# A change to a kernel

A Trainium2 kernel in raw Bass. Each change is traced through the code before it is run; then its result is given, and at the end why.

## The inputs

From the reference program:

~~~python
D_MODEL = 1024
BATCH = 1
SEQ = 1024
DEPTH = 1
DEC_BATCH = 8
DEC_SEQ = 1
PAST_LEN = 4096
PAGE_SIZE = 128
D_CONV = 512
CONV_W = 3
N_HEADS = 8
Q_LORA = 384
KV_LORA = 256
NOPE_DIM = 64
ROPE_DIM = 32
V_DIM = 64
QK_DIM = NOPE_DIM + ROPE_DIM
ROPE_BASE = 10000.0
ATTN_SCALE = QK_DIM ** -0.5
Q_BLOCK = 128
N_GROUPS = 4
EXP_PER_GROUP = 8
N_EXPERTS = N_GROUPS * EXP_PER_GROUP
TOP_K = 2
D_EXPERT = 512
MOE_BLOCK = 128
DN_ALPHA = (2 * DEPTH) ** 0.25
DN_BETA = (8 * DEPTH) ** -0.25
LN_EPS = 1e-5
RMS_EPS = 1e-6
_IN_SPLITS = (D_CONV, 2 * D_CONV, 3 * D_CONV, 3 * D_CONV + Q_LORA,
              3 * D_CONV + Q_LORA + KV_LORA, 3 * D_CONV + Q_LORA + KV_LORA + ROPE_DIM,
              3 * D_CONV + Q_LORA + KV_LORA + ROPE_DIM + D_MODEL)
IN_COLS = 3 * D_CONV + Q_LORA + KV_LORA + ROPE_DIM + 2 * D_MODEL
kernel_name = 'hybrid_conv_mla_hmoe_step'
~~~

The reference program's inputs, by name, type and shape:

~~~text
x_prompt: float32 [1, 1024, 1024]
x_sample: float32 [8, 1, 1024]
cache_ckv: float32 [1, 320, 128, 256]
cache_krope: float32 [1, 320, 128, 32]
state_conv: float32 [1, 8, 2, 512]
page_table: int32 [8, 32]
w_in: float32 [1, 1024, 4256]
conv_w: float32 [1, 3, 512]
q_norm_g: float32 [1, 384]
w_uq: float32 [1, 384, 768]
kv_norm_g: float32 [1, 256]
w_uk: float32 [1, 256, 8, 64]
w_uv: float32 [1, 256, 8, 64]
w_br_conv: float32 [1, 512, 1024]
w_br_attn: float32 [1, 512, 1024]
w_o: float32 [1, 1024, 1024]
ln1_g: float32 [1, 1024]
ln1_b: float32 [1, 1024]
router_w_group: float32 [1, 1024, 4]
router_b_group: float32 [1, 4]
router_w_expert: float32 [1, 1024, 32]
router_b_expert: float32 [1, 32]
w_gate: float32 [1, 32, 1024, 512]
w_up: float32 [1, 32, 1024, 512]
w_down: float32 [1, 32, 512, 1024]
ln2_g: float32 [1, 1024]
ln2_b: float32 [1, 1024]
~~~

## The kernel

This version passes the check below. Parts that the changes do not touch are left out, as marked.

~~~python
from contextlib import ExitStack
import numpy as np
import concourse.bass as bass
from concourse import mybir
F32 = mybir.dt.float32
I32 = mybir.dt.int32
U32 = mybir.dt.uint32
ALU = mybir.AluOpType
ACT = mybir.ActivationFunctionType
AX_X = mybir.AxisListType.X
ds = bass.ds
P = 128
D = 1024
SEQ = 1024
NS = 8
T = SEQ + NS
NT = SEQ // P + 1
KD = D // P
DC = 512
NH = 8
QL_ = 384
CL = 256
NOPE, ROPE, VD = 64, 32, 64
QK = NOPE + ROPE
SCALE = QK ** -0.5
PAGE = 128
NPG = 32
RT = 8
NLD = NPG // RT
# ... lines 30 to 36 left out
NOVER = (2 * T - 1) // P
NBLK = NE + NOVER
SP3 = T // 3
NEG = -1e30
C_B, C_C, C_H = 0, DC, 2 * DC
C_Q = 3 * DC
C_KV = C_Q + QL_
C_KR = C_KV + CL
C_GC = C_KR + ROPE
C_GA = C_GC + D
def rows_of(t):
    return P if t < NT - 1 else NS
class Chain:
    def __init__(self, eng, sem):
        self.eng, self.sem, self.base, self.n = eng, sem, 0, 0
    def link(self, ins):
        self.n += 1
        ins.then_inc(self.sem, 1)
        self.eng.wait_ge(self.sem, self.base + self.n)
    def enter(self, i, per):
        self.base0, self.per, self.n0 = self.base + self.n, per, 0
        self.base, self.n = self.base0 + i * per, 0
    def leave(self, turns):
        assert self.n == self.per, (self.n, self.per)
        self.base, self.n = self.base0 + turns * self.per, 0
def build(nc, a):
    ctx = ExitStack()
    with ctx:
        def sem(name):
            return ctx.enter_context(nc.semaphore(name))
        arena = ctx.enter_context(nc.sbuf_tensor("arena", [P, 53200], F32))
        psum = ctx.enter_context(nc.psum_tensor("psum", [P, 8, 512], F32))
        ctx.enter_context(nc.allow_non_contiguous_dma(reason="small vectors laid out over partitions"))
        def at(off, *shape):
            n = int(np.prod(shape))
            v = arena[:, off:off + n]
            if len(shape) == 2:
                v = v.rearrange("p (a b) -> p a b", b=shape[1])
            if len(shape) == 3:
                v = v.rearrange("p (a b c) -> p a b c", b=shape[1], c=shape[2])
            return v
# ... lines 78 to 85 left out
        Z0, Z1, Z2, Z3, Z4, END = 0, 9216, 17472, 25664, 50240, 53200
        HALF_W = Z3 + 3 * KD * FE
        xT = at(Z0, KD, T)
# ... lines 89 to 97 left out
        oT = z(4, T)
        wring = z(6, KD, P)
        ckv_off = z.o
        ckvT = z(2, T)
# ... lines 102 to 104 left out
        cqT = z(3, T)
        cosT = z(T)
        sinT = z(T)
# ... lines 108 to 129 stand in the diff
        krt_s = wring[:, 3, :, :].rearrange("p (a g) c -> p a (g c)", a=2)
        s_prob = at(kr_off, NKG * P)
        z = Zone(free3 + CL + ROPE, Z4)
        o_part = [z(CL) for _ in range(NS - 2)]
# ... lines 134 to 176 left out
        oh_row = z(2 * NT, P)
        oh_blk, oh_w = z(2 * NT, NBLK), z(2 * NT, NBLK)
# ... lines 179 to 186 left out
        ident = z(P)
# ... lines 188 to 190 left out
        mask = z(P)
# ... lines 192 to 194 left out
        st_nat = z(DC)
# ... lines 196 to 203 left out
        w_uv = z(2, NH * VD)
        cache_idx = z(NS * NLD)
        q_bd = z(4, 2, NS)
        q_lat = z(2, NS, NH)
# ... lines 208 to 216 stand in the diff
        egroup = z(NE)
        r_bias = z(NG + NE)
# ... lines 219 to 229 left out
        blk_tok, w_slot = z(NBLK), z(NBLK)
# ... lines 231 to 237 left out
        w_ld = [sem(f"w_ld{i}") for i in range(6)]
        proj_done = sem("proj_done")
# ... lines 240 to 247 left out
        nat_ev = sem("nat_ev")
        NAT_OUT = [32 * ((NT - q + 1) // 2) for q in range(2)]
# ... lines 250 to 270 stand in the diff
        kt_done, kt_act, kt_dve = sem("kt_done"), sem("kt_act"), sem("kt_dve")
        krt_done, krt_act = sem("krt_done"), sem("krt_act")
# ... lines 273 to 279 left out
        wconv_ld = [sem(f"wconv_ld{i}") for i in range(3)]
        cfill_done, c_act, cu_dve = sem("cfill_done"), sem("c_act"), sem("cu_dve")
        gate_ld, GATE_BASE = w_ld, (16, 16, 48, 16)
# ... lines 283 to 297 left out
        ow_ld, ox_ld, ov_out = sem("ow_ld"), sem("ox_ld"), sem("ov_out")
        wt_rdy, ws_done, ws_dve = sem("wt_rdy"), sem("ws_done"), sem("ws_dve")
# ... lines 300 to 319 stand in the diff
        def slot_of_fill(m):
# ... lines 321 to 333 left out
        NPRE, SUM_KV, SUM_Q = 8, 3, 7
        third = lambda v: v.rearrange("p (b n) -> p b n", n=SP3)
# ... lines 336 to 338 left out
        def _(sp):
# ... lines 340 to 347 left out
            def load_w(slot, col, n=P, at_=0):
                sp.dma_start(wring[:, slot, :, at_:at_ + n], w_in[:, :, col:col + n]).then_inc(w_ld[slot], 16)
# ... lines 350 to 355 left out
            load_w(2, C_KR, 16, ROPE + 16)
            for j in range(3):
                load_w(3 + j, C_Q + j * P)
            sp.dma_start(a["new_conv_sample"][0, :, 0, :], a["state_conv"][0, :, 1, :]).then_inc(pass_out, 16)
# ... lines 360 to 380 stand in the diff
                if t < NT - 1:
                    o1, o2 = a["new_ckv_prompt"][0, 0, t * P:t * P + r, :], a["new_krope_prompt"][0, 0, t * P:t * P + r, :]
                else:
# ... lines 384 to 410 stand in the diff
                for g, w in enumerate((w_bc, w_ba)):
                    sp.dma_start(wring[:, 2 * par + g, 0:4, :], w[:, :, ds(j * P, P)]).then_inc(wgate_ld[2 * par + g], 16)
                    sp.dma_start(gate_in[:, 2 * par + g, :], gates[ds(j, 1), g, :, :].rearrange("a p n -> (a p) n")).then_inc(gate_ld[2 * par + g], 16)
            for q in range(2):
                sp.wait_ge(gate_out[q], 16 * NH)
            sp.wait_ge(cfill_done, 12)
# ... lines 417 to 441 left out
            def weights(e):
                one = lambda n: a[n][0, ds(e, 1)].rearrange("o (p k) n -> p (o k) n", p=P)
# ... lines 444 to 493 left out
        def _(pool):
# ... lines 495 to 516 left out
            pool.dma_start(pt_i.bitcast(I32), a["page_table"].rearrange("b (g q) -> q (b g)", q=RT)).then_inc(idx_i, 16)
# ... lines 518 to 520 left out
            RW = P // RT
            pool.affine_select(out=sel, in_=sel, compare_op=ALU.is_ge, fill=0.0, base=0, pattern=[[1, P]], channel_multiplier=-RW).then_inc(pool_sel, 1)
# ... lines 523 to 529 stand in the diff
                for g in range(NLD):
                    off = bass.IndirectOffsetOnAxis(ap=cache_idx[:, b * NLD + g:b * NLD + g + 1].bitcast(U32), axis=0)
# ... lines 532 to 541 stand in the diff
                load_cache(b)
            pool.wait_ge(small_left, OUT_LEFT)
            pool.wait_ge(ue_out, 32)
            pool.wait_ge(m_dve, KD)
# ... lines 546 to 549 left out
            def gather_block(blk, par, loaded):
                off = bass.IndirectOffsetOnAxis(ap=blk_tok[:, blk:blk + 1].bitcast(U32), axis=0)
                pool.indirect_dma_start(xg[:, par, :], None, h_rows, off, bounds_check=T - 1, oob_is_err=False).then_inc(loaded, 16)
# ... lines 553 to 591 left out
        def _(pe):
            mm = nc.tensor.matmul
# ... lines 594 to 619 left out
            for n in range(NPRE):
# ... lines 621 to 624 left out
                else:
                    slot = n if n < SUM_KV else n - 1
# ... lines 627 to 641 left out
            for t in range(NT):
                r = rows_of(t)
                if t < NQ:
                    if t >= 2:
                        pe.wait_ge(v_act, t - 1)
# ... lines 647 to 651 left out
                for c in range(2):
                    nc.tensor.transpose(psum[0:r, 6 + t % 2, c * P:(c + 1) * P], ckvT[:, c, t * P:t * P + r], ident)
                nc.tensor.transpose(psum[0:r, 6 + t % 2, CL:CL + ROPE], krT[0:ROPE, t * P:t * P + r],
                                    ident[0:ROPE, 0:ROPE]).then_inc(nat_done, 1)
            pe.wait_ge(nat_ev, NT)
# ... lines 657 to 734 stand in the diff
                    i, rest = divmod(m, 3 * 3 * KD)
                    u, kb = divmod(rest, 3 * KD)
                    k, t = divmod(kb, 3)
                    if kb == 0:
                        pe.wait_ge(wconv_ld[u], 16 * i + 16)
                        if u == 1:
                            pe.wait_ge(c_act, i + 1)
                        elif 2 * i + u > 0:
                            pe.wait_ge(cu_dve, 2 * i + u // 2)
                    ins = mm(psum[:, FB + t, 0:SP3], wring[:, u, k, :], xT[:, k, t * SP3:(t + 1) * SP3], start=(k == 0), stop=(k == KD - 1))
# ... lines 745 to 752 stand in the diff
            ins.then_inc(small_pe, 1)
            fill(8)
            pe.wait_ge(small_left, WT_LEFT)
            pe.wait_ge(qs_dve, NH)
# ... lines 757 to 761 left out
            fill(8)
            pe.wait_ge(small_left, PROD_LEFT)
            for c, r in ((0, P), (1, P), (2, ROPE)):
# ... lines 765 to 772 stand in the diff
                    pe.wait_ge(kn_ld[par][G], 32 * (b // 2) + 32)
# ... lines 774 to 864 left out
            for h in range(NH):
                for c in range(2):
                    ins = mm(psum[0:VD, 6, h * NS:(h + 1) * NS], w_uv[:, c, h * VD:(h + 1) * VD], o_lat[:, c, :, h], start=(c == 0), stop=(c == 1))
            ins.then_inc(small_pe, 1)
            pe.wait_ge(cu_dve, 8)
            for j in range(4):
# ... lines 871 to 876 stand in the diff
                    j = 2 * i + par
                    for g, (src, free) in enumerate(((convT, yc_dve), (oT, ya_dve))):
                        pe.wait_ge(wgate_ld[2 * par + g], 16 * (NH // 2) + 16 * i + 16)
# ... lines 880 to 935 left out
            def down(w, par):
                for k in range(4):
# ... lines 938 to 943 stand in the diff
                pe.wait_ge(te_dve, e + 1)
# ... lines 945 to 952 left out
                if not first:
                    pe.wait_ge(we_ld[1 - par][2], 16 * (half + par - 1) + 16)
                    pe.wait_ge(th_act, e)
# ... lines 956 to 970 stand in the diff
            with pe.Fori(0, NE // 2 - 1) as i:
# ... lines 972 to 997 left out
        def _(act):
# ... lines 999 to 1003 left out
            for k, dsts in enumerate((((0, ckvT[:, 0, :]), (1, ckvT[:, 1, :])), ((4, cqT[:, 0, :]), (5, cqT[:, 1, :]), (6, cqT[:, 2, :])))):
                for n, dst in dsts:
                    act.wait_ge(proj_done, n + 1)
                    nc.scalar.copy(third(dst), bset(n % 2)).then_inc(setev[n % 2], 1)
                act.wait_ge(setev[1], (SUM_KV, SUM_Q)[k] // 2 + 1)
                nc.scalar.activation(rs[:, k, :], rs[:, k, :], ACT.Sqrt).then_inc(std_ready, 1)
            for t in range(NT):
# ... lines 1011 to 1052 stand in the diff
                for i in conv_due(b, k, 0):
                    act.wait_ge(cfill_done, 3 * i + 1)
                    nc.scalar.copy(third(u_sb[:, 2:2 + T]), fill_ps()).then_inc(c_act, 1)
            def keys_left(b, g):
                act.wait_ge(kt_done, NKG * b + g + 1)
                nc.scalar.copy(kt_s[g // 2 % 2][:, 0, g % 2, :, :], psum[:, 0, :].rearrange("p (r n) -> p r n", n=P)).then_inc(kt_act, 1)
            def rope_turned(b, half):
                act.wait_ge(krt_done, 2 * b + half + 1)
                nc.scalar.copy(krt_s[:, half, :], psum[:, 5, :]).then_inc(krt_act, 1)
            def exp_scores(b):
                act.wait_ge(smax_dve, b + 1)
                nc.scalar.activation(s_prob, psum[:, 6:8, :].rearrange("p b n -> p (b n)"), ACT.Exp, bias=s_neg[:, b:b + 1], scale=SCALE,
                                     accum_out=s_sum[:, b:b + 1]).then_inc(sp_act, 1)
# ... lines 1066 to 1182 left out
        def _(dve):
            chain = Chain(dve, dve_chain)
# ... lines 1185 to 1201 left out
            for k, (xs, g, n, width, at_step) in enumerate(((ckvT, kvg, 2, CL, SUM_KV), (cqT, qg, 3, QL_, SUM_Q))):
                if k == 1:
# ... lines 1204 to 1211 left out
                    for c in range(3):
                        if c == 2:
                            dve.wait_ge(idx_done, 1)
                            nc.vector.tensor_scalar(cache_idx.bitcast(I32), psum[:, 7, 0:NS * NLD], float(P // RT), row_f, ALU.mult, ALU.add).then_inc(idx_ready, 1)
                        dve.wait_ge(setev[c % 2], (4 + c) // 2 + 1)
                        tt(sq[:, 2 + c, :], cqT[:, c, :], cqT[:, c, :], ALU.mult).then_inc(sq_ready, 1)
                dve.wait_ge(proj_done, at_step + 1)
                nc.vector.tensor_scalar(third(rs[:, k, :]), bset(1), 1.0 / width, RMS_EPS, ALU.mult, ALU.add).then_inc(setev[1], 1)
# ... lines 1220 to 1225 left out
                ins.then_inc(norm_ready, 1)
            for par in range(2):
# ... lines 1228 to 1234 stand in the diff
                nc.vector.tensor_copy(q_bd[NOPE * par:NOPE * (par + 1), ds(pair, 1), par, :].rearrange("p a b -> p (a b)"), q[0:NOPE, SEQ:T])
                dve.wait_ge(q_dve, h + 1)
# ... lines 1237 to 1273 stand in the diff
            link(nc.vector.tensor_copy(wukT[:, 0:2, :], psum[:, 5, :].rearrange("p (i n) -> p i n", n=CL)))
            nc.vector.tensor_copy(wukT[:, 2:4, :], psum[:, 6, :].rearrange("p (i n) -> p i n", n=CL)).then_inc(small_left, 1)
# ... lines 1276 to 1283 left out
            tt(s_self[0:ROPE, 2, :].rearrange("p (b h) -> p b h", h=NH), q_rot[0:ROPE, :, 0, :],
               krT[0:ROPE, SEQ:T].rearrange("p (b o) -> p b o", o=1).broadcast_to([ROPE, NS, NH]), ALU.mult).then_inc(small_left, 1)
# ... lines 1286 to 1511 left out
            def down_right(e, par, reuse=True):
# ... lines 1513 to 1515 left out
                ts(yo[:, par, 512:D], psum[:, 6, :], w_slot[:, ds(e, 1)], None, ALU.mult).then_inc(y_dve, 1)
            def dve_expert(e, par, reuse=True):
                dve.wait_ge(th_done, e - 1)
# ... lines 1519 to 1529 stand in the diff
            down_right(0, 0, reuse=False)
            dve_expert(2, 0, reuse=False)
            with dve.Fori(1, NE // 2 - 1) as i:
# ... lines 1533 to 1598 left out
~~~

## The check

Each version is built for the chip and then run in the instruction-level simulator with its race detector on. The run must end, and the outputs must be finite and agree with the reference within bounds. A version can fail by a data race, a semaphore race, a deadlock, NaN or inf, wrong values, a read of memory that it has not written, or a refusal by the build. The simulator fills memory that was never written with NaN and refuses most reads of bytes that still belong to an earlier tile. The race detector takes semaphore waits and drains, with what follows from them, as order. Queue order serves between TensorE's matmuls and transposes, except in the row-tile case below; on another engine it does not order a compute instruction's write after an earlier compute instruction's read, whatever the distance. It also counts as data races, when nothing orders them, two engines on one PSUM bank and 32-partition quadrant, reads included; two matmuls from different row tiles of one tiling mode into one bank and quadrant; and two Pool instructions in which different Q7 cores both read or both write the same 16 partitions, the cores being counted from each operand's start partition. A wait on an engine's compute instruction covers its earlier compute instructions. Most reads of SBUF or PSUM bytes last written under another tensor's name are refused, padding included.

## Change 1, to the kernel above

~~~diff
--- before.py
+++ after.py
@@ -108,22 +108,21 @@
         free3 = z.o
         nat = z(2, CL + ROPE)
         z = Zone(Z1, Z2)
-        v_sb = z(SEQ // P, NH, VD + 1)
-        o_nat = z(SEQ // P, NH * VD)
+        v_sb = z(SEQ // P, NH, VD)
+        gate_st = [z(T), at(free3 + 2 * (CL + ROPE), T)]
+        qT = z(2, T)
         z = Zone(Z2, Z3)
-        prob = z(SEQ)
-        probT = z(SEQ // P, P)
+        rec_all = at(Z2, 4, SEQ)
+        prob = z(2, SEQ)
+        probT = z(2, SEQ // P, P)
         kT = z(2, SEQ)
-        qT = z(2, T)
-        wuq = z(3, P)
-        wuk = z(2, NOPE)
-        gate_st0 = z(T)
-        gate_st = [gate_st0, at(free3 + 2 * (CL + ROPE), T)]
+        wuq = [z(3, P) for _ in range(2)]
+        wuk = z(2, P)
         ring45 = wring[:, 4:6, :, :].rearrange("p a b c -> p (a b) c")
         rope_tmp = ring45.rearrange("p a c -> p (a c)")[:, 0:T]
         wuk_all = cosT[:, 0:2 * NH * NOPE].rearrange("p (c n) -> p c n", c=2)
         wukT = sinT[:, 0:4 * CL].rearrange("p (i n) -> p i n", i=4)
-        kn = [at(Z2, NLD, RT, CL), at(Z1, NLD, RT, CL)]
+        kn = [at(Z1, NLD, RT, CL), at(Z2, NLD, RT, CL)]
         kr_in = [at(cq_off + i * 1024, NLD, RT * ROPE) for i in range(2)]
         kt_s = [v.rearrange("p (c g r n) -> p c g r n", c=2, g=2, r=4) for v in
                 (ring45.rearrange("p a c -> p (a c)"), at(ckv_off, 2048))]
@@ -208,9 +207,11 @@
         q_rot = z(NS, 4, NH)
         o_lat = z(2, NS, NH)
         self_s = z(NS * NH)
-        a_max = z(8)
-        a_neg = z(8)
-        a_rec = z(8)
+        a_max = z(16)
+        a_neg = z(16)
+        a_sum = st_nat[:, 0:64]
+        a_rec = st_nat[:, 64:128]
+        rec_t = st_nat[0:64, 128:256]
         z = Zone(small, END)
         m1, m2, m12 = z(NT, NE), z(NT, NE), z(NT, NE)
         cum = z(NT + 1, NE)
@@ -250,21 +251,21 @@
         nat_out = [sem("nat_out0"), sem("nat_out1")]
         ue_done, ue_ev, ue_out = sem("ue_done"), sem("ue_ev"), sem("ue_out")
         pass_out = sem("pass_out")
-        wuq_ld, wuk_ld = sem("wuq_ld"), sem("wuk_ld")
+        wuq_ld, wuk_ld = [sem("wuq_ld0"), sem("wuq_ld1")], sem("wuk_ld")
         wuv_ld = sem("wuv_ld")
         wgate_ld = [sem(f"wgate_ld{i}") for i in range(4)]
-        pool_v = sem("pool_v")
         v_done, v_act = sem("v_done"), sem("v_act")
-        q_done, k_done = sem("q_done"), sem("k_done")
-        fill_done = sem("fill_done")
-        fill_act = sem("fill_act")
-        q_dve, k_act = sem("q_dve"), sem("k_act")
+        k_done = sem("k_done")
+        chunk_done, chunk_act = sem("chunk_done"), sem("chunk_act")
+        q_dve, k_act, k_dve = sem("q_dve"), sem("k_act"), sem("k_dve")
         qs_dve = sem("qs_dve")
         s_done, max_dve, exp_act = sem("s_done"), sem("max_dve"), sem("exp_act")
         pt_done, pt_act, pt_dve = sem("pt_done"), sem("pt_act"), sem("pt_dve")
         pv_done, o_dve = sem("pv_done"), sem("o_dve")
         gate_out = [sem("gate_out0"), sem("gate_out1")]
-        ot_done, ot_act, ot_dve = sem("ot_done"), sem("ot_act"), sem("ot_dve")
+        rec_step, on_pool = sem("rec_step"), sem("on_pool")
+        REC_DVE, REC_PE, REC_ACT = 1, 2, 3
+        rec_out, rec_ld, REC_BASE = w_ld[4], w_ld[5], 16
         pool_sel, idx_i, idx_done, idx_ready = sem("pool_sel"), sem("idx_i"), sem("idx_done"), sem("idx_ready")
         idx_f = sem("idx_f")
         kn_ld = [[sem(f"kn_ld{p}{g}") for g in range(NLD)] for p in range(2)]
@@ -300,20 +301,32 @@
         nb_dve, n_act = sem("nb_dve"), sem("n_act")
         g_dve, f_pool, f_out = sem("g_dve"), sem("f_pool"), sem("f_out")
         f_ld = x_ld + w_ld
-        F_BASE = [16 * 2 * (NT // 3)] * 3 + [b + 16 * (KD // 2) for b in GATE_BASE] + [16, 16]
+        F_BASE = [16 * 2 * (NT // 3)] * 3 + [b + 16 * (KD // 2) for b in GATE_BASE] + [32, 48]
         ah_act, ah_out = sem("ah_act"), [sem("ah_out0"), sem("ah_out1")]
         gates = nc.dram_tensor("gates", (KD, 2, P, T), F32).ap()
         h_rows = nc.dram_tensor("h_rows", (T, D), F32).ap()
+        rec_rows = nc.dram_tensor("rec_rows", (NH * (SEQ // P), P), F32).ap()
         sums = nc.dram_tensor("sums", (T + P, D), F32).ap()
         block = ctx.enter_context(nc.Block())
         NQ = SEQ // P
-        scores_ps = psum[:, 0:2, :].rearrange("p b n -> p (b n)")
         FB = 2
         def fill_ps(rows=P, lo=0):
             return psum[lo:lo + rows, FB:FB + 3, 0:SP3]
-        SHARES = [(0, 0, 5), (0, 5, 10), (0, 10, 13), (0, 13, 16), (0, 16, 20), (0, 20, 24),
-                  (1, 0, 3), (1, 3, 6), (1, 6, 8), (1, 8, 11), (1, 11, 13), (1, 13, 16), (1, 16, 18), (1, 18, 21),
-                  (1, 21, 22), (1, 22, 24)]
+        NPAIR = NH // 2
+        GB, OB = 5, 4
+        PRE = 6
+        PAIR_FILLS = ((4, 3, 3, 3),) + ((3, 3, 3, 3),) * 5 + ((3, 3, 3, 0), (0, 3, 2, 3))
+        def scores_ps(hh):
+            return psum[:, 2 * hh:2 * hh + 2, :].rearrange("p b n -> p (b n)")
+        def gate_chunk(p, j):
+            return 6 + 18 * p + j + (6 if j == 11 and p < NPAIR - 1 else 0)
+        def q_chunk(p, hh, b):
+            return 3 * hh + b + (6 + 18 * (p - 1) + 11 if p else 0)
+        def fills_before(i, k):
+            return (PRE if i or k >= 0 else 0) + sum(map(sum, PAIR_FILLS[:i])) + sum(PAIR_FILLS[i][:max(k, 0)])
+        def right_halves(n):
+            p, rest = divmod(n + 1, 2 * NQ)
+            return NQ * p + max(0, rest - NQ)
         w_in = a["w_in"][0].rearrange("(k p) n -> p k n", p=P)
         FILLS = (5, 4, 3, 1, 4, 2, 4, 2, 6)
         PRE_FILLS, N_FILLS = 24, 12 * 3 * KD
@@ -360,21 +373,23 @@
             sp.dma_start(w_uv, a["w_uv"][0].rearrange("(c p) h d -> p c (h d)", p=P)).then_inc(wuv_ld, 16)
             w_uq = a["w_uq"][0].rearrange("(c p) n -> p c n", p=P)
             w_uk = a["w_uk"][0].rearrange("(c p) h d -> p c (h d)", p=P)
-            def load_head(h):
-                sp.dma_start(wuq[:, :, 0:QK], w_uq[:, :, ds(h * QK, QK)]).then_inc(wuq_ld, 16)
-                sp.dma_start(wuq[:, :, QK:QK + 16], w_uq[:, :, ds(h * QK + NOPE + 16, 16)]).then_inc(wuq_ld, 16)
-                sp.dma_start(wuq[:, :, QK + 16:P], w_uq[:, :, ds(h * QK + NOPE, 16)]).then_inc(wuq_ld, 16)
-                sp.dma_start(wuk[:, :, :], w_uk[:, :, ds(h * NOPE, NOPE)]).then_inc(wuk_ld, 16)
-            def load_gates(h, par):
-                for g, col in enumerate((C_GC, C_GA)):
-                    sp.dma_start(wring[:, 2 * par + g, :, :], w_in[:, :, ds(col + h * P, P)]).then_inc(wgate_ld[2 * par + g], 16)
-            def store_gates(h):
-                for g in range(2):
-                    sp.wait_ge(fill_act, 3 * h + 2 + g)
-                    sp.dma_start(gates[ds(h, 1), g, :, :].rearrange("a p n -> (a p) n"), gate_st[g]).then_inc(gate_out[g], 16)
-            load_head(0)
-            sp.wait_ge(proj_done, 2)
-            load_gates(0, 0)
+            def load_heads(p):
+                for hh in range(2):
+                    c = (2 * p + hh) * QK
+                    sp.dma_start(wuq[hh][:, :, 0:QK], w_uq[:, :, c:c + QK]).then_inc(wuq_ld[hh], 16)
+                    sp.dma_start(wuq[hh][:, :, QK:QK + 16], w_uq[:, :, c + NOPE + 16:c + QK]).then_inc(wuq_ld[hh], 16)
+                    sp.dma_start(wuq[hh][:, :, QK + 16:P], w_uq[:, :, c + NOPE:c + NOPE + 16]).then_inc(wuq_ld[hh], 16)
+                sp.dma_start(wuk, w_uk[:, :, 2 * p * NOPE:2 * (p + 1) * NOPE]).then_inc(wuk_ld, 16)
+            def load_gate(p, s):
+                col = (C_GC, C_GA)[s % 2] + (2 * p + s // 2) * P
+                sp.dma_start(wring[:, s, :, :], w_in[:, :, col:col + P]).then_inc(wgate_ld[s], 16)
+            def store_gate(p, s):
+                sp.wait_ge(chunk_act, gate_chunk(p, 3 * s + 2) + 1)
+                sp.dma_start(gates[2 * p + s // 2, s % 2, :, :], gate_st[s % 2]).then_inc(gate_out[s % 2], 16)
+            load_heads(0)
+            for s, n in enumerate((2, 2, 3, 5)):
+                sp.wait_ge(proj_done, n)
+                load_gate(0, s)
             for t in range(NT):
                 r = rows_of(t)
                 sp.wait_ge(nat_ev, t + 1)
@@ -384,27 +399,35 @@
                     o1, o2 = a["new_ckv_sample"][0, :, 0, :], a["new_krope_sample"][0, :, 0, :]
                 sp.dma_start(o1, nat[0:r, t % 2, 0:CL]).then_inc(nat_out[t % 2], 16)
                 sp.dma_start(o2, nat[0:r, t % 2, CL:CL + ROPE]).then_inc(nat_out[t % 2], 16)
-            with sp.Fori(0, NH // 2 - 1) as i:
-                for par in range(2):
-                    h = 2 * i + par
-                    sp.wait_ge(k_done, h + 1)
-                    load_head(h + 1)
-                    load_gates(h + 1, 1 - par)
-                    store_gates(h)
-            sp.wait_ge(k_done, NH - 1)
-            load_head(NH - 1)
-            load_gates(NH - 1, 1)
-            store_gates(NH - 2)
-            store_gates(NH - 1)
+            for p in range(NPAIR - 1):
+                sp.wait_ge(chunk_done, q_chunk(p, 1, 2) + 1)
+                sp.wait_ge(k_done, p + 1)
+                load_heads(p + 1)
+                for s in range(4):
+                    sp.wait_ge(chunk_done, gate_chunk(p, 3 * s + 2) + 1)
+                    load_gate(p + 1, s)
+                    store_gate(p, s)
+            def load_conv(j, u):
+                col = (C_C, C_H, C_B)[u] + j * P
+                sp.dma_start(wring[:, u, :, :], w_in[:, :, col:col + P]).then_inc(wconv_ld[u], 16)
             sp.wait_ge(q_dve, NH)
             sp.dma_start(wuk_all, w_uk).then_inc(wuk_ld, 16)
-            for j in range(4):
-                for u, col in enumerate((C_C, C_H, C_B)):
-                    if j == 0:
-                        sp.wait_ge(fill_done, 2 * NH if u == 2 else 2 * NH - 2)
-                    else:
-                        sp.wait_ge(cfill_done, 3 * j - 2 + u)
-                    sp.dma_start(wring[:, u, :, :], w_in[:, :, col + j * P:col + (j + 1) * P]).then_inc(wconv_ld[u], 16)
+            for s in range(4):
+                if s < 3:
+                    sp.wait_ge(chunk_done, gate_chunk(NPAIR - 1, 3 * s + 2) + 1)
+                    load_conv(0, s)
+                store_gate(NPAIR - 1, s)
+            sp.wait_ge(rec_step, REC_ACT)
+            sp.dma_start(rec_rows, rec_t).then_inc(rec_out, 16)
+            sp.wait_ge(rec_out, REC_BASE + 16)
+            sp.wait_ge(o_dve, NQ * NPAIR)
+            for hh in range(2):
+                one = rec_rows.rearrange("(c h i) q -> h c (i q)", h=2, i=NQ)[hh]
+                sp.dma_start(rec_all[VD * hh:VD * (hh + 1)], one.partition_broadcast(VD)).then_inc(rec_ld, 16)
+            for j in range(1, 4):
+                for u in range(3):
+                    sp.wait_ge(cfill_done, 3 * j - 2 + u)
+                    load_conv(j, u)
             w_bc = a["w_br_conv"][0].rearrange("(k p) n -> p k n", p=P)
             w_ba = a["w_br_attn"][0].rearrange("(k p) n -> p k n", p=P)
             def load_branch(j, par):
@@ -523,7 +546,6 @@
             pool.wait_ge(pool_sel, 3)
             pool.affine_select(out=sel, in_=sel, compare_op=ALU.is_ge, fill=0.0, base=RW - 1, pattern=[[-1, P]], channel_multiplier=RW).then_inc(pool_sel, 1)
             pool.wait_ge(proj_done, NPRE)
-            pool.memset(v_sb[:, :, :, VD:VD + 1], 1.0).then_inc(pool_v, 1)
             ckv_rows = a["cache_ckv"][0].rearrange("n (s r) c -> (n s) (r c)", r=RT)
             kr_rows = a["cache_krope"][0].rearrange("n (s r) c -> (n s) (r c)", r=RT)
             def load_cache(b):
@@ -532,10 +554,13 @@
                     pool.indirect_dma_start(kn[b % 2][:, g, :, :].rearrange("p r c -> p (r c)"), None, ckv_rows, off).then_inc(kn_ld[b % 2][g], 16)
                     pool.indirect_dma_start(kr_in[b % 2][:, g, :], None, kr_rows, off).then_inc(kn_ld[b % 2][g], 16)
             pool.wait_ge(idx_ready, 1)
-            pool.wait_ge(o_dve, NQ * NH)
+            pool.wait_ge(o_dve, NQ * NPAIR)
             pool.wait_ge(gate_out[0], 16 * NH)
             load_cache(0)
-            pool.wait_ge(ot_done, NQ)
+            pool.wait_ge(rec_ld, REC_BASE + 32)
+            for c in range(4):
+                pool.tensor_tensor(oT[:, c, 0:SEQ], oT[:, c, 0:SEQ], rec_all[:, c, :], ALU.mult).then_inc(on_pool, 1)
+            pool.wait_ge(on_pool, 4)
             load_cache(1)
             for b in range(2, NS):
                 pool.wait_ge(spv_done, b - 1)
@@ -657,78 +682,99 @@
             pe.wait_ge(setev[1], NPRE // 2)
             pe.wait_ge(norm_ready, 2)
             pe.wait_ge(v_act, NQ)
-            pe.wait_ge(pool_v, 1)
-            def project_head(h):
-                pe.wait_ge(wuq_ld, 48 * h + 48)
-                pe.wait_ge(fill_act, 3 * h)
-                for k in range(3):
-                    for b in range(3):
-                        ins = mm(psum[:, FB + b, 0:SP3], wuq[:, k, :], cqT[:, k, b * SP3:(b + 1) * SP3], start=(k == 0), stop=(k == 2))
-                ins.then_inc(q_done, 1)
-                pe.wait_ge(wuk_ld, 16 * h + 16)
+            def next_chunk(n):
+                if n >= 3:
+                    pe.wait_ge(chunk_act, n - 2)
+                return psum[:, GB + n % 3, 0:SP3]
+            def gate_fill(p, lo, hi):
+                for m in range(lo, hi):
+                    j, k = divmod(m, KD)
+                    s, b = divmod(j, 3)
+                    if m % (3 * KD) == 0:
+                        pe.wait_ge(wgate_ld[s], 16 * (p + 1))
+                    n = gate_chunk(p, j)
+                    out = next_chunk(n) if k == 0 else psum[:, GB + n % 3, 0:SP3]
+                    ins = mm(out, wring[:, s, k, :], xT[:, k, b * SP3:(b + 1) * SP3], start=(k == 0), stop=(k == KD - 1))
+                    if k == KD - 1:
+                        ins.then_inc(chunk_done, 1)
+            def project_q(p, hh):
+                pe.wait_ge(wuq_ld[hh], 48 * (p + 1))
+                for b in range(3):
+                    out = next_chunk(q_chunk(p, hh, b))
+                    for k in range(3):
+                        ins = mm(out, wuq[hh][:, k, :], cqT[:, k, b * SP3:(b + 1) * SP3], start=(k == 0), stop=(k == 2))
+                    ins.then_inc(chunk_done, 1)
+            def project_k(p):
+                pe.wait_ge(wuk_ld, 16 * (p + 1))
+                if p:
+                    pe.wait_ge(pt_act, 2 * NQ * p - 1)
+                    pe.wait_ge(pt_dve, right_halves(2 * NQ * p - 2))
                 for k in range(2):
                     for b in range(2):
-                        ins = mm(psum[0:NOPE, b, :], wuk[:, k, :], ckvT[:, k, b * 512:(b + 1) * 512], start=(k == 0), stop=(k == 1))
+                        ins = mm(psum[:, b, :], wuk[:, k, :], ckvT[:, k, b * 512:(b + 1) * 512], start=(k == 0), stop=(k == 1))
                 ins.then_inc(k_done, 1)
-            def head(h, par, last):
-                def fill(n):
-                    g, lo, hi = SHARES[n]
-                    slot = 2 * par + g
-                    if lo == 0:
-                        pe.wait_ge(wgate_ld[slot], 8 * (h - par) + 16)
-                        pe.wait_ge(fill_act, 3 * h + 1 + g)
-                    for u in range(lo, hi):
-                        k, b = u // 3, u % 3
-                        ins = mm(psum[:, FB + b, 0:SP3], wring[:, slot, k, :], xT[:, k, b * SP3:(b + 1) * SP3], start=(k == 0), stop=(k == KD - 1))
-                    if hi == 3 * KD:
-                        ins.then_inc(fill_done, 1)
-                def scores(i):
-                    L = (i + 1) * P
-                    for b in range(0, L, 512):
-                        w = min(512, L - b)
-                        ins = mm(psum[:, b // 512, 0:w], qT[0:QK, par, i * P:(i + 1) * P], kT[0:QK, par, b:b + w], start=True, stop=True)
-                    ins.then_inc(s_done, 1)
-                def turn(i):
-                    pe.wait_ge(exp_act, NQ * h + i + 1)
-                    for k in range(i + 1):
-                        ins = nc.tensor.transpose(psum[:, 5 + k // 4, k % 4 * P:(k % 4 + 1) * P], prob[:, k * P:(k + 1) * P], ident)
-                    ins.then_inc(pt_done, 1)
-                def values(i):
-                    pe.wait_ge(pt_act, NQ * h + i + 1)
-                    if i >= 4:
-                        pe.wait_ge(pt_dve, NQ // 2 * h + i - 3)
-                    pe.wait_ge(o_dve, NQ * h + i)
-                    for k in range(i + 1):
-                        ins = mm(psum[:, 7, 0:VD + 1], probT[:, k, :], v_sb[:, k, ds(h, 1), :].rearrange("p a d -> p (a d)"), start=(k == 0), stop=(k == i))
-                    ins.then_inc(pv_done, 1)
-                fill(0)
-                pe.wait_ge(q_dve, h + 1)
-                pe.wait_ge(k_act, h + 1)
-                scores(0)
-                fill(1)
+            def scores(p, i, hh):
+                n = 2 * (NQ * p + i) + hh
+                if i == 0:
+                    pe.wait_ge(q_dve, 2 * p + hh + 1)
+                    pe.wait_ge(k_act, p + 1)
+                    pe.wait_ge(k_dve, p + 1)
+                if n >= 2:
+                    pe.wait_ge(pt_act, n - 1)
+                    pe.wait_ge(pt_dve, right_halves(n - 2))
+                L = (i + 1) * P
+                for b in range(0, L, 512):
+                    w = min(512, L - b)
+                    ins = mm(psum[:, 2 * hh + b // 512, 0:w], qT[0:QK, hh, i * P:(i + 1) * P], kT[0:QK, hh, b:b + w], start=True, stop=True)
+                ins.then_inc(s_done, 1)
+            def turn(p, i, hh):
+                pe.wait_ge(exp_act, 2 * (NQ * p + i) + hh + 1)
+                for k in range(i + 1):
+                    ins = nc.tensor.transpose(psum[:, 2 * hh + k // 4, k % 4 * P:(k % 4 + 1) * P], prob[:, hh, k * P:(k + 1) * P], ident)
+                ins.then_inc(pt_done, 1)
+            def values(p, i):
+                n = 2 * (NQ * p + i) + 1
+                pe.wait_ge(pt_act, n + 1)
+                pe.wait_ge(pt_dve, right_halves(n))
+                pe.wait_ge(o_dve, NQ * p + i)
+                for k in range(i + 1):
+                    for hh in range(2):
+                        ins = mm(psum[VD * hh:VD * (hh + 1), OB, 0:P], v_sb[:, k, 2 * p + hh, :], probT[:, hh, k, :],
+                                 start=(k == 0), stop=(k == i), skip_group_check=True)
+                ins.then_inc(pv_done, 1)
+            def pair_fill(p, i, k):
+                gate_fill(p, fills_before(i, k), fills_before(i, k) + PAIR_FILLS[i][k])
+            project_q(0, 0)
+            project_q(0, 1)
+            project_k(0)
+            for p in range(NPAIR):
+                more = p + 1 < NPAIR
+                gate_fill(p, 0, PRE)
+                scores(p, 0, 0)
+                scores(p, 0, 1)
                 for i in range(NQ):
-                    turn(i)
+                    if i == NQ - 1 and more:
+                        project_q(p + 1, 1)
+                    pair_fill(p, i, 0)
+                    turn(p, i, 0)
+                    pair_fill(p, i, 1)
                     if i + 1 < NQ:
-                        scores(i + 1)
-                        fill(2 * i + 2)
-                    elif not last:
-                        project_head(h + 1)
-                    values(i)
+                        scores(p, i + 1, 0)
+                    turn(p, i, 1)
+                    pair_fill(p, i, 2)
                     if i + 1 < NQ:
-                        fill(2 * i + 3)
-            project_head(0)
-            with pe.Fori(0, NH // 2 - 1) as i:
-                for par in range(2):
-                    head(2 * i + par, par, False)
-            head(NH - 2, 0, False)
-            head(NH - 1, 1, True)
-            pe.wait_ge(o_dve, NQ * NH)
-            for t in range(NQ):
-                if t >= 2:
-                    pe.wait_ge((ot_act, ot_dve)[t % 2], t // 2)
-                for c in range(4):
-                    ins = nc.tensor.transpose(psum[:, t % 2, c * P:(c + 1) * P], o_nat[:, t, c * P:(c + 1) * P], ident)
-                ins.then_inc(ot_done, 1)
+                        scores(p, i + 1, 1)
+                    elif more:
+                        project_k(p + 1)
+                    if i == NQ - 2 and more:
+                        project_q(p + 1, 0)
+                    pair_fill(p, i, 3)
+                    values(p, i)
+            pe.wait_ge(rec_step, REC_DVE)
+            pe.wait_ge(pt_act, 2 * NQ * NPAIR)
+            pe.wait_ge(pt_dve, NQ * NPAIR)
+            pe.wait_ge(o_dve, NQ * NPAIR)
+            nc.tensor.transpose(psum[0:64, 0, 0:P], a_rec, ident).then_inc(rec_step, 1)
             filled = [0]
             def fill(n):
                 for m in range(filled[0], min(filled[0] + n, N_FILLS)):
@@ -745,8 +791,8 @@
                     if kb == 3 * KD - 1:
                         ins.then_inc(cfill_done, 1)
                 filled[0] += n
-            pe.wait_ge(wuk_ld, 16 * NH + 16)
-            pe.wait_ge(fill_act, 3 * NH)
+            pe.wait_ge(wuk_ld, 16 * NPAIR + 16)
+            pe.wait_ge(chunk_act, 18 * NPAIR)
             for i in range(4):
                 for c in range(2):
                     ins = nc.tensor.transpose(psum[:, 5 + i // 2, (i % 2) * CL + c * P:(i % 2) * CL + (c + 1) * P], wuk_all[:, c, i * P:(i + 1) * P], ident)
@@ -765,8 +811,7 @@
                 ins = mm(psum[:, 7, 256:256 + NS * NH], ones[0:r, :], s_self[0:r, c, :], start=(c == 0), stop=(c == 2))
             ins.then_inc(small_pe, 1)
             fill(8)
-            pe.wait_ge(ot_act, NQ // 2)
-            pe.wait_ge(ot_dve, NQ // 2)
+            pe.wait_ge(rec_step, REC_ACT)
             def turn_keys(b, g):
                 par, G, r0 = b % 2, g // 2, 4 * (g % 2)
                 if r0 == 0:
@@ -871,6 +916,7 @@
                 ins = nc.tensor.transpose(psum[0:10, 1, j * P:(j + 1) * P], uend[:, j, :], ident)
             ins.then_inc(ue_done, 1)
             pe.wait_ge(small_left, OUT_LEFT)
+            pe.wait_ge(on_pool, 4)
             pe.wait_ge(ue_ev, 1)
             with pe.Fori(0, KD // 2) as i:
                 for par in range(2):
@@ -938,6 +984,12 @@
                     for n in range(2):
                         ins = mm(psum[:, 5 + n, :], hhT[:, par, k, :], w[:, k, n * 512:(n + 1) * 512], start=(k == 0), stop=(k == 3))
                 return ins
+            def slot_weights():
+                pe.wait_ge(wt_rdy, 1)
+                for n in range(2 * NT):
+                    r = rows_of(n % NT)
+                    ins = mm(psum[:, 7, 0:NBLK], oh_row[0:r, n, :], oh_w[0:r, n, :], start=(n == 0), stop=(n == 2 * NT - 1))
+                ins.then_inc(ws_done, 1)
             def expert(e, half, par, first=False, last=False):
                 pe.wait_ge(we_ld[par][0], 16 * half + 16)
                 pe.wait_ge(te_act, e + 1)
@@ -956,15 +1008,12 @@
                     pe.wait_ge(y_act, e - 1)
                     pe.wait_ge(y_dve, e - 1)
                     down(we[1 - par][2], 1 - par).then_inc(d_done, 1)
+                else:
+                    slot_weights()
                 pe.wait_ge(hu_dve, e + 1)
                 pe.wait_ge(th_act, e)
                 turn_hidden(par).then_inc(th_done, 1)
             pe.wait_ge(blk_dve, 1)
-            pe.wait_ge(wt_rdy, 1)
-            for n in range(2 * NT):
-                r = rows_of(n % NT)
-                ins = mm(psum[:, 7, 0:NBLK], oh_row[0:r, n, :], oh_w[0:r, n, :], start=(n == 0), stop=(n == 2 * NT - 1))
-            ins.then_inc(ws_done, 1)
             pe.wait_ge(xg_ld[0], 16)
             turn_block(0).then_inc(te_done, 1)
             expert(0, 0, 0, first=True)
@@ -1011,42 +1060,76 @@
                 r = rows_of(t)
                 if t < NQ:
                     act.wait_ge(v_done, t + 1)
-                    nc.scalar.copy(v_sb[:, t, :, 0:VD], psum[:, t % 2, :].rearrange("p (h d) -> p h d", d=VD)).then_inc(v_act, 1)
+                    nc.scalar.copy(v_sb[:, t, :, :], psum[:, t % 2, :].rearrange("p (h d) -> p h d", d=VD)).then_inc(v_act, 1)
                 act.wait_ge(nat_done, t + 1)
                 if t >= 2:
                     act.wait_ge(nat_out[t % 2], 32 * (t // 2))
                 nc.scalar.copy(nat[0:r, t % 2, :], psum[0:r, 6 + t % 2, 0:CL + ROPE]).then_inc(nat_ev, 1)
-            def take_qk(h, par):
-                act.wait_ge(q_done, h + 1)
-                nc.scalar.copy(third(qT[:, par, :]), fill_ps()).then_inc(fill_act, 1)
-                act.wait_ge(k_done, h + 1)
-                nc.scalar.copy(kT[0:NOPE, par, :], scores_ps[0:NOPE, :]).then_inc(k_act, 1)
-            def act_head(h, par, last):
-                for i in range(NQ):
-                    L = (i + 1) * P
-                    act.wait_ge(max_dve, NQ * h + i + 1)
-                    nc.scalar.activation(prob[:, 0:L], scores_ps[:, 0:L], ACT.Exp, bias=a_neg[:, i:i + 1], scale=SCALE).then_inc(exp_act, 1)
-                    if i in (2, NQ - 1):
-                        g = 0 if i == 2 else 1
-                        act.wait_ge(fill_done, 2 * h + g + 1)
-                        act.wait_ge(gate_out[g], 16 * h)
-                        nc.scalar.copy(third(gate_st[g]), fill_ps()).then_inc(fill_act, 1)
-                    act.wait_ge(pt_done, NQ * h + i + 1)
-                    w = min(L, 512)
-                    nc.scalar.copy(probT[:, 0:w // P, :].rearrange("p k n -> p (k n)"), psum[:, 5, 0:w]).then_inc(pt_act, 1)
-                if not last:
-                    take_qk(h + 1, 1 - par)
+            def gates_left(p, lo, hi):
+                for j in range(3 * 4):
+                    if lo <= KD * j + KD - 1 < hi:
+                        s, b = divmod(j, 3)
+                        n = gate_chunk(p, j)
+                        act.wait_ge(chunk_done, n + 1)
+                        if b == 0:
+                            act.wait_ge(gate_out[s % 2], 16 * (2 * p + s // 2))
+                        nc.scalar.copy(gate_st[s % 2][:, b * SP3:(b + 1) * SP3], psum[:, GB + n % 3, 0:SP3]).then_inc(chunk_act, 1)
+            def q_left(p, hh, b):
+                n = q_chunk(p, hh, b)
+                act.wait_ge(chunk_done, n + 1)
+                if p:
+                    act.wait_ge(qs_dve, 2 * (p - 1) + hh + 1)
+                nc.scalar.copy(qT[:, hh, b * SP3:(b + 1) * SP3], psum[:, GB + n % 3, 0:SP3]).then_inc(chunk_act, 1)
+            def k_left(p):
+                act.wait_ge(k_done, p + 1)
+                nc.scalar.copy(kT[0:NOPE, 0, :], scores_ps(0)[0:NOPE]).then_inc(k_act, 1)
+            def exps(p, i, hh):
+                n = 2 * (NQ * p + i) + hh
+                L = (i + 1) * P
+                h = 2 * p + hh
+                act.wait_ge(max_dve, n + 1)
+                nc.scalar.activation(prob[:, hh, 0:L], scores_ps(hh)[:, 0:L], ACT.Exp, bias=a_neg[:, n % 16:n % 16 + 1], scale=SCALE,
+                                     accum_out=a_sum[:, NQ * h + i:NQ * h + i + 1]).then_inc(exp_act, 1)
+            def turned_left(p, i, hh):
+                act.wait_ge(pt_done, 2 * (NQ * p + i) + hh + 1)
+                w = min((i + 1) * P, 512)
+                nc.scalar.copy(probT[:, hh, 0:w // P, :].rearrange("p k n -> p (k n)"), psum[:, 2 * hh, 0:w]).then_inc(pt_act, 1)
+            def pair_gates(p, i, k):
+                gates_left(p, fills_before(i, k), fills_before(i, k) + PAIR_FILLS[i][k])
             for q in range(2):
                 act.wait_ge(nat_out[q], 32 * ((NT - q + 1) // 2))
-            take_qk(0, 0)
-            with act.Fori(0, NH // 2 - 1) as i:
-                for par in range(2):
-                    act_head(2 * i + par, par, False)
-            act_head(NH - 2, 0, False)
-            act_head(NH - 1, 1, True)
-            for t in range(0, NQ, 2):
-                act.wait_ge(ot_done, t + 1)
-                nc.scalar.copy(oT[:, :, t * P:(t + 1) * P], psum[:, t % 2, :].rearrange("p (c n) -> p c n", n=P)).then_inc(ot_act, 1)
+            for hh in range(2):
+                for b in range(3):
+                    q_left(0, hh, b)
+            k_left(0)
+            for p in range(NPAIR):
+                more = p + 1 < NPAIR
+                gates_left(p, 0, PRE)
+                exps(p, 0, 0)
+                exps(p, 0, 1)
+                for i in range(NQ):
+                    if i == NQ - 1 and more:
+                        for b in range(3):
+                            q_left(p + 1, 1, b)
+                    pair_gates(p, i, 0)
+                    turned_left(p, i, 0)
+                    pair_gates(p, i, 1)
+                    turned_left(p, i, 1)
+                    pair_gates(p, i, 2)
+                    if i + 1 < NQ:
+                        exps(p, i + 1, 0)
+                    if i == NQ - 2 and more:
+                        q_left(p + 1, 0, 0)
+                        q_left(p + 1, 0, 1)
+                    if i + 1 < NQ:
+                        exps(p, i + 1, 1)
+                    elif more:
+                        k_left(p + 1)
+                    if i == NQ - 2 and more:
+                        q_left(p + 1, 0, 2)
+                    pair_gates(p, i, 3)
+            act.wait_ge(rec_step, REC_PE)
+            nc.scalar.copy(rec_t, psum[0:64, 0, 0:P]).then_inc(rec_step, 1)
             for q in range(2):
                 act.wait_ge(gate_out[q], 16 * NH)
             def conv_c(b, k):
@@ -1228,7 +1311,7 @@
                 link(nc.vector.tensor_copy(kT[NOPE:QK, par, :], krT[0:ROPE, 0:SEQ]))
             def rotate(h, par, pair):
                 q = qT[:, par, :]
-                dve.wait_ge(fill_act, 3 * h + 1)
+                dve.wait_ge(chunk_act, q_chunk(pair, par, 2) + 1)
                 link(tt(rope_tmp[NOPE:QK, :], q[QK:P, :], sinT[QK:P, :], ALU.mult))
                 link(tt(q[NOPE:QK, :], q[NOPE:QK, :], cosT[NOPE:QK, :], ALU.mult))
                 tt(q[NOPE:QK, :], q[NOPE:QK, :], rope_tmp[NOPE:QK, :], ALU.add).then_inc(q_dve, 1)
@@ -1237,37 +1320,46 @@
                 for j in range(4):
                     ins = nc.vector.tensor_copy(q_rot[ROPE * j:ROPE * (j + 1), :, j, ds(h, 1)], q[NOPE:QK, SEQ:T].rearrange("p (b o) -> p b o", o=1))
                 ins.then_inc(qs_dve, 1)
-            def dve_head(h, par, pair, last):
-                def soft(i):
-                    dve.wait_ge(s_done, NQ * h + i + 1)
-                    L = (i + 1) * P
-                    link(tt(scores_ps[:, L - P:L], scores_ps[:, L - P:L], mask, ALU.add))
-                    link(nc.vector.tensor_reduce(a_max[:, i:i + 1], scores_ps[:, 0:L], AX_X, ALU.max))
-                    nc.vector.tensor_scalar(a_neg[:, i:i + 1], a_max[:, i:i + 1], -SCALE, None, ALU.mult).then_inc(max_dve, 1)
-                soft(0)
+            def soft(p, i, hh):
+                n = 2 * (NQ * p + i) + hh
+                c = n % 16
+                dve.wait_ge(s_done, n + 1)
+                L = (i + 1) * P
+                v = scores_ps(hh)
+                link(tt(v[:, L - P:L], v[:, L - P:L], mask, ALU.add))
+                link(nc.vector.tensor_reduce(a_max[:, c:c + 1], v[:, 0:L], AX_X, ALU.max))
+                nc.vector.tensor_scalar(a_neg[:, c:c + 1], a_max[:, c:c + 1], -SCALE, None, ALU.mult).then_inc(max_dve, 1)
+            def turned_right(p, i, hh):
+                dve.wait_ge(pt_done, 2 * (NQ * p + i) + hh + 1)
+                nc.vector.tensor_copy(probT[:, hh, 4:i + 1, :].rearrange("p k n -> p (k n)"), psum[:, 2 * hh + 1, 0:(i - 3) * P]).then_inc(pt_dve, 1)
+            def k_right(p):
+                dve.wait_ge(k_done, p + 1)
+                nc.vector.tensor_copy(kT[0:NOPE, 1, :], scores_ps(0)[NOPE:2 * NOPE]).then_inc(k_dve, 1)
+            def out_left(p, i):
+                dve.wait_ge(pv_done, NQ * p + i + 1)
+                nc.vector.tensor_copy(oT[:, p, i * P:(i + 1) * P], psum[:, OB, 0:P]).then_inc(o_dve, 1)
+            for hh in range(2):
+                rotate(hh, hh, 0)
+            k_right(0)
+            for p in range(NPAIR):
+                more = p + 1 < NPAIR
+                soft(p, 0, 0)
+                soft(p, 0, 1)
                 for i in range(NQ):
-                    if i >= 4:
-                        dve.wait_ge(pt_done, NQ * h + i + 1)
-                        nc.vector.tensor_copy(probT[:, 4:i + 1, :].rearrange("p k n -> p (k n)"), psum[:, 6, 0:(i - 3) * P]).then_inc(pt_dve, 1)
-                    if i + 1 < NQ:
-                        soft(i + 1)
-                    elif not last:
-                        rotate(h + 1, 1 - par, pair + par)
-                    dve.wait_ge(pv_done, NQ * h + i + 1)
-                    link(nc.vector.reciprocal(a_rec[:, i:i + 1], psum[:, 7, VD:VD + 1]))
-                    nc.vector.tensor_scalar(o_nat[:, i, ds(h * VD, VD)], psum[:, 7, 0:VD], a_rec[:, i:i + 1], None, ALU.mult).then_inc(o_dve, 1)
-            rotate(0, 0, 0)
-            LH = 3 * NQ + 2
-            with dve.Fori(0, NH // 2 - 1) as i:
-                chain.enter(i, 2 * LH)
-                for par in range(2):
-                    dve_head(2 * i + par, par, i, False)
-                chain.leave(NH // 2 - 1)
-            dve_head(NH - 2, 0, NH // 2 - 1, False)
-            dve_head(NH - 1, 1, NH // 2 - 1, True)
-            for t in range(1, NQ, 2):
-                dve.wait_ge(ot_done, t + 1)
-                nc.vector.tensor_copy(oT[:, :, t * P:(t + 1) * P], psum[:, t % 2, :].rearrange("p (c n) -> p c n", n=P)).then_inc(ot_dve, 1)
+                    if i == NQ - 1 and more:
+                        rotate(2 * p + 2, 0, p + 1)
+                    for hh in range(2):
+                        if i >= 4:
+                            turned_right(p, i, hh)
+                        if i + 1 < NQ:
+                            soft(p, i + 1, hh)
+                    if i == NQ - 1 and more:
+                        rotate(2 * p + 3, 1, p + 1)
+                        k_right(p + 1)
+                    if i == NQ - 1 and not more:
+                        dve.wait_ge(exp_act, 2 * NQ * NPAIR)
+                        nc.vector.reciprocal(a_rec, a_sum).then_inc(rec_step, 1)
+                    out_left(p, i)
             for q in range(2):
                 dve.wait_ge(gate_out[q], 16 * NH)
             dve.wait_ge(small_pe, WT_PE)
@@ -1519,11 +1611,11 @@
                 swiglu(e, par)
                 rows_right(e + 1, 1 - par)
                 down_right(e - 1, 1 - par, reuse)
-            dve.wait_ge(ws_done, 1)
-            nc.vector.tensor_copy(w_slot, psum[:, 7, 0:NBLK]).then_inc(ws_dve, 1)
             rows_right(0, 0)
             swiglu(0, 0)
             rows_right(1, 1)
+            dve.wait_ge(ws_done, 1)
+            nc.vector.tensor_copy(w_slot, psum[:, 7, 0:NBLK]).then_inc(ws_dve, 1)
             dve.wait_ge(ws_dve, 1)
             swiglu(1, 1)
             rows_right(2, 0)
~~~

### Trace

Step 1. Hunks in order.
- Layout: `v_sb` loses its ones column. `gate_st[0]` and `qT` move to Z1. `prob`, `probT`, `wuq` double, `wuk` widens to P, `rec_all` lies at Z2, `kn` swaps its regions.
- `a_max`, `a_neg` grow to 16; `a_sum`, `a_rec`, `rec_t` lie in `st_nat`.
- Semaphores `chunk_*`, `k_dve`, `rec_step`, `on_pool` appear; `w_ld[4]`, `w_ld[5]` are reused.
- `F_BASE` ends in 32, 48; DRAM `rec_rows`; chunk-number helpers.
- SP: loads by head pair, gate stores, the `rec_rows` trip.
- Pool: the memset goes, four multiplies on `oT` arrive.
- PE: heads in pairs; banks 0-3 scores, 4 output, 5-7 chunks.
- PE: waits renamed; `on_pool` before the branches; `slot_weights` moves into expert 0.
- ACT and DVE: matching pair loops; the `w_slot` copy moves after `rows_right(1, 1)`.

Step 2. Space. Z1 to Z2 is 8256 words: 4096 + 1032 + 2064 = 7192. Z2 to Z3 is 8192: 2048 + 2048 + 2048 + 768 + 256 = 7168. Both fit. `rec_all` covers Z2 to Z2+4096, exactly `prob` and `probT`.

Step 3. Do chunk numbers agree between engines? `PAIR_FILLS` sums to 13 + 60 + 9 + 8 = 90, plus PRE gives 96 = 12·8. Before i=6 there are 79 fills, after it 88, so gates 0 to 10 end before `project_q(p + 1, 0)`. Gate 11 starts at i=7, k=1, after both q projections. `gate_chunk(0, 11)` = 6+11+6 = 23, and `q_chunk(1, 0, 0)` = 17 to `q_chunk(1, 1, 2)` = 22. In pair 3, j=11 gives 71, total 72 = `18 * NPAIR`. ACT leaves them in the same order.

Step 4. Banks 5-7. `pe.wait_ge(chunk_act, n - 2)` means chunk n-3, the last user of bank n%3, has left. The first three chunks follow `nat_ev` NT and the `setev`, `norm_ready` waits.

Step 5. Scores banks. For p=0, i=0, hh=0, n=0: no bank wait beyond `k_act`, `k_dve`, which empty banks 0 and 1 of the key projection. For n=10 (i=5): `pt_act` 9 covers turned n=8, and `right_halves(8)`=1 covers its right copy. At p=1, n=16: `pt_act` 15, `right_halves(14)` = 7, with n=14 the seventh. `turn` overwrites the scores only after `exp_act`, which follows `max_dve`. ACT reads bank 2hh while DVE reads 2hh+1. `k_left` reads partitions 0-63 and `k_right` 64-127, different quadrants, which the PSUM page of the Trainium skill allows at once.

Step 6. Do `prob`, `probT`, `qT`, `kT` suffer a write over a pending read? `exps` n+2 waits `max_dve`, DVE waited `s_done`, and PE issued those scores after `turn` n. A wait on a PE instruction covers its earlier ones, so `prob` is ordered. `turned_left(i+1)` waits `pt_done` of a turn issued after `values(i)`. `q_left(p+1, 0, ·)` waits chunks issued after `scores(p, 7, 0)`, and hh=1 likewise at i=7. `k_left` waits `k_done`, after all scores of pair p.

Step 7. `values`: two 64-row outputs at partitions 0 and 64 of bank 4, K=128, both with `start` at k=0. The PSUM page clears has_written per bank and written quadrant, so hh=1's start leaves hh=0's bits. One row tile only. `o_dve` NQ·p+i frees the bank.

Step 8. Deadlock at i=6 and 7? PE at i=6: `turn(1)`, fill, `scores(7, 1)`, `project_q(p+1, 0)`, `values(6)`. ACT: `exps(7, 0)`, q 0, q 1, `exps(7, 1)`, q 2. DVE: `soft(7, 0)`, `soft(7, 1)`, then `out_left(6)`. Each awaits only earlier items. At i=7 `project_q(p+1, 1)` needs the hh=0 chunks, already left by ACT. `project_k` needs `turned_left(7, 0)`, which ACT does before `k_left`. DVE's rotate needs q chunks, then both right copies. No cycle.

Step 9. SP loads. Could the extra `wuk_ld` load (`wuk_all`) help meet `project_k(3)`'s wait for 64? SP first passes `chunk_done` for gate 11 of pair 2, whose last fill (i=7, k=3) PE issues after `project_k(3)`. So the wait was already passed. `gate_out[s % 2]` at `16 * (2 * p + s // 2)` counts exactly the earlier stores of that buffer, one in flight at a time. The overwritten `cosT` is finished with at `q_dve` NH.

Step 10. Reciprocals. `a_sum` column 8h+i is written by every exp; DVE waits `exp_act` 64. `rec_step` rises DVE, PE, ACT, each waiting for the last. The transpose goes to bank 0 after `pt_act` 64 and `pt_dve` 32. Row 8h+i, rearranged `(c h i) q`, gives head 2c+hh on partitions 64hh, matching `oT[:, p]`. `rec_out` waits 32 before the reads back; `rec_ld` 48; `F_BASE` 32 and 48 agree. `o_dve` 32 frees `prob` and `probT` before the broadcast.
Other uses of `st_nat` stand in left-out lines; its last reader is not visible.

Step 11. Pool. `pool.tensor_tensor` works SBUF to SBUF, all starting at partition 0, each c disjoint. It waits for `o_dve` and `rec_ld`; `pe.wait_ge(on_pool, 4)` guards the branch reads. `kn[0]` at Z1 covers `v_sb`, `gate_st[0]`, `qT`: closed by `o_dve` and `gate_out[0]` 128. `kn[1]` at Z2 waits `on_pool` 4. `kr_in` over `cqT` follows `o_dve`.

Step 12. PE after attention: conv fills use banks 2-4, free by `pt_act`, `pt_dve`, `o_dve`; the wuk transposes in 5 and 6 wait `chunk_act` 72; key turns in bank 0 wait REC_ACT. ACT reaches the `rec_t` copy with nothing behind it pending.

Step 13. `slot_weights` now writes bank 7 after expert 0's gate and up work. DVE reads it after `swiglu(0, 0)`, whose `hu_dve` releases `turn_hidden(0)`. Does `turn_hidden` use bank 7? `down` uses 5 and 6; the hidden, block and gate banks are in left-out lines, as is ACT's wait on `ws_dve`. If bank 7 were shared, nothing printed would order PE's hidden transposes after DVE's copy. The first reader on DVE comes after `dve.wait_ge(ws_dve, 1)`, placed after `rows_right(1, 1)` already, so on DVE no cycle arises: PE's wait for `hu_dve` 1 needs only `swiglu(0, 0)`, which precedes DVE's wait for `ws_done`. This stays open only on unseen lines.

Step 14. Removed parts. The ones column, `pool_v`, `o_nat` and `ot_*` have no remaining reader in printed lines. `chain` is now used unrolled; `link` waits base+n, which stays consistent. The DVE copies shift 64 partitions between legal starts.

Step 15. The printed lines close every new order. The riskiest new access visible is `rec_all` over `prob` and `probT`, closed by `sp.wait_ge(o_dve, NQ * NPAIR)`. The residual risk is bank 7 in expert 0 and `st_nat`, both in left-out lines; a fault there would most likely be a data race. A pass is forecast.

Verdict before the run: it passes the check (chance of passing: 72 in 100).

### Result

The version passed the check. It also gave the right result on a Trainium2 chip.

## Why change 1 passed

A near version failed with a data race:

~~~text
PsumBankConflict: PSUM bank conflict (core 0): PE WRITE(psum) and the earlier DVE READ(psum) both use PSUM bank 4, partitions 0-31, and nothing orders them: the earlier instruction is DVE instruction #63 and engine PE is only synchronized with DVE instructions through #62.
Prior Instruction I-7272 : DVE TensorCopy wait:S[pv_done]>=1 out=[dt.float32@arena_set+29792:[[53200, 128], [1, 128]]] in=[dt.float32@psum_set+2048:[[4096, 128], [1, 128]]]  update:S[o_dve]++1
[cut]
~~~

From that version to this one:

~~~diff
--- before.py
+++ after.py
@@ -737,9 +737,8 @@
                 pe.wait_ge(pt_act, n + 1)
                 pe.wait_ge(pt_dve, right_halves(n))
-                if NQ * p + i >= 4:
-                    pe.wait_ge(o_dve, NQ * p + i - 3)
+                pe.wait_ge(o_dve, NQ * p + i)
                 for k in range(i + 1):
                     for hh in range(2):
-                        ins = mm(psum[VD * hh:VD * (hh + 1), OB, (i % 4) * P:(i % 4 + 1) * P], v_sb[:, k, 2 * p + hh, :], probT[:, hh, k, :],
+                        ins = mm(psum[VD * hh:VD * (hh + 1), OB, 0:P], v_sb[:, k, 2 * p + hh, :], probT[:, hh, k, :],
                                  start=(k == 0), stop=(k == i), skip_group_check=True)
                 ins.then_inc(pv_done, 1)
@@ -1339,5 +1338,5 @@
             def out_left(p, i):
                 dve.wait_ge(pv_done, NQ * p + i + 1)
-                nc.vector.tensor_copy(oT[:, p, i * P:(i + 1) * P], psum[:, OB, (i % 4) * P:(i % 4 + 1) * P]).then_inc(o_dve, 1)
+                nc.vector.tensor_copy(oT[:, p, i * P:(i + 1) * P], psum[:, OB, 0:P]).then_inc(o_dve, 1)
             for hh in range(2):
                 rotate(hh, hh, 0)
~~~

The change could most easily have broken at bank `OB = 4`, the single PSUM bank where every query block's output lands before DVE copies it out. `values` guards it with `pe.wait_ge(o_dve, NQ * p + i)`: `values(0, 1)` waits for `o_dve` 1, so the copy of block 0 is complete before PE writes bank 4 again.

The near version placed block i in columns `(i % 4) * P` and waited only `if NQ * p + i >= 4`, for `NQ * p + i - 3`. Blocks 1 to 3 had no `o_dve` wait. Its message names DVE reading psum offset 2048, which is 4·512, bank 4 column 0, under `wait:S[pv_done]>=1`: `out_left(0, 0)`. The PE writer carries no id; likely it is `values(0, 1)`, in columns 128 to 255. The columns are disjoint, but the rule counts bank and 32-partition quadrant. That rule stands in the message, and the Trainium skill's PSUM page states the same with disjoint columns measured to collide.

The stricter wait makes no cycle. On DVE `out_left(p, i)` follows the `soft(p, i + 1, hh)` calls, from i = 4 the `turned_right(p, i, hh)` copies, and at i = 7 `rotate` and `k_right` or, in the last pair, the reciprocal; PE issues the work that all of these need before `values(p, i)`.

The trace in hindsight. The forecast was right. Step 7 decided it: "`o_dve` NQ·p+i frees the bank" is the line whose weaker form failed in the near version, though the step gave it one clause and step 15 named `rec_all` as the riskiest access. 96 fills, 72 chunks, `pt_dve` 32 and the 32 and 48 of `F_BASE` all hold. Step 5 tested the first scores for hh=0 only and left banks 2 and 3 at hh=1 unexamined. Steps 10 and 13 rested on left-out lines for other uses of `st_nat` and the bank of the hidden transposes. The pass settles both doubts for the simulator's check; the right result on the chip is one observed run.

To carry over. When matmul outputs are spread over columns of one PSUM bank to let a copy-out lag behind, check that PE still waits for each copy before its next write to that bank and quadrant, since disjoint columns give no separation.
